# Two-sequence encoder layer: input projections, two attention mixers, gated convolutional MLP

A Trainium2 kernel in raw Bass, and a series of changes to it. Each change is traced through the code, then its result is given.

The kernel runs `N_SEQ` sequences through six phases, and each engine's `end` raises `s_phase`, on which SP's `begin` waits before it enters a later phase. SP issues the loads and the output stores, PE multiplies and transposes into PSUM, and ACT and DVE split operands into a high and a low part, so that in the projections and the MLP three matmul passes stand for one product. In the input phase eight token tiles pass through normalisation, transposition, splitting and the low-rank projections, while the weight units take turns in the single buffer `wst`. Both attention mixers and the MLP work on their own staged buffers, and `x1` holds the residual. Ordering between engines comes from counted semaphores, and inside the loop over sequences the printed waits have thresholds that grow with the sequence index.

## The inputs

The reference program's inputs, by name, type and shape:

~~~text
x_prompt: float32 [1, 1024, 1024]
x_sample: float32 [1, 1024, 1024]
g_attn: float32 [1, 1024]
w_in: float32 [1, 1024, 1952]
g_q_lora: float32 [1, 256]
w_uq: float32 [1, 256, 768]
g_kv_lora: float32 [1, 128]
w_ukv: float32 [1, 128, 1024]
g_out_a: float32 [1, 512]
g_out_b: float32 [1, 512]
w_o: float32 [1, 1024, 1024]
g_ffn: float32 [1, 1024]
w_up: float32 [1, 1024, 5632]
w_conv: float32 [1, 3, 5632]
b_conv: float32 [1, 5632]
w_down: float32 [1, 2816, 1024]
g_final: float32 [1024]
~~~

## The kernel

This version passes the check below. Parts that the changes do not touch are left out, as marked.

~~~python
from contextlib import ExitStack
import concourse.bass as bass
from concourse import mybir
ALU = mybir.AluOpType
ACT = mybir.ActivationFunctionType
AXX = mybir.AxisListType.X
F32 = mybir.dt.float32
F32R = mybir.dt.float32r
BF16 = mybir.dt.bfloat16
P = 128
N_SEQ = 2
S = 1024
D = 1024
NT = S // P
NK = D // P
HEADS = 8
HA = 64
ROT = 32
HB = HA + ROT
WA = HEADS * HA
RQ, RKV = 256, 128
RC = RQ + RKV
F = 2816
NCH = F // (2 * P)
COL = 256
EPS = 1e-6
NEG_HUGE = -1e30
MASK_W = 2 * S - P
SCALE_A = float(HA) ** -0.5
SCALE_B = float(HB) ** -0.5
U_C, U_QK, U_V = 2, 4, 2
U_IN = U_C + U_QK + U_V
U_O = D // COL
U_ALL = U_IN + U_O
KV_COLS = RKV + ROT
EV_SEQ = (U_ALL - U_C) * NT
ROT_SEQ = (2 + U_QK) * NT
PHASES = 6
ENGINES = 4
LO_CREDIT = 2
EV_CREDIT = 4
YA_CREDIT = 2
ONE = 1
def encoder_kernel(nc: bass.Bass, x_seqs, g_attn, w_in, g_q, w_uq, g_kv, w_ukv, g_out, w_o, g_ffn,
                   w_up, conv_wb, w_down, g_final, ident, stack_ident, cos_a, sin_a, cos_b, sin_b,
                   log_count, out):
    with ExitStack() as ctx:
        used = set()
        def place(name, shape, dt, offset_kb):
            return nc.alloc_sbuf_tensor_at(name, shape, dt, offset=BASE + int(offset_kb * 1024))
        def sem(name):
            return ctx.enter_context(nc.semaphore(name))
        BASE = 16512
        R_O, R_C, R_Q, R_X, R_REST = 3.5, 35.5, 67.5, 131.5, 195.5
# ... lines 55 to 115 left out
        NUQ, NUKV = HEADS * HB, HEADS * 2 * HA
# ... lines 117 to 145 left out
        pair = [ctx.enter_context(nc.psum_tensor(f"pair{i}", [P, 2 * 512], F32)) for i in range(4)]
        def bank(i):
            return pair[i // 2][:, 512 * (i % 2):512 * (i % 2) + 512]
        s_phase, s_passed = sem("phase_ended"), sem("wait_passed")
        s_idn, s_const, s_eps = sem("identity_landed"), sem("constants_landed"), sem("eps_set")
        s_x = [sem(f"x_tile_landed{i}") for i in range(2)]
        s_inw, s_gin, s_wst, s_whi, s_wlo = sem("input_tables_landed"), sem("input_gain_landed"), sem("w_unit_landed"), sem("w_hi_split"), sem("w_lo_split")
        s_ss, s_std, s_rs, s_xn = sem("squares_summed"), sem("rms_ready"), sem("rrms_ready"), sem("tile_normalised")
        s_tr, s_ahi, s_alo = sem("tile_transposed"), sem("act_hi_split"), sem("act_lo_split")
        s_mm, s_eva, s_evd = sem("unit_product_ready"), sem("unit_evicted_by_act"), sem("unit_evicted_by_dve")
        s_css, s_cstd, s_crs, s_cn = sem("c_squares"), sem("c_rms"), sem("c_rrms"), sem("c_normalised")
        s_ctr, s_chi, s_clo, s_rot = sem("c_transposed"), sem("c_hi_split"), sem("c_lo_split"), sem("rotary_products")
        s_bw, s_bhi, s_blo = sem("b_weights_landed"), sem("b_weights_hi"), sem("b_weights_lo")
        s_bmm, s_bea, s_bed = sem("b_product_ready"), sem("b_evicted_by_act"), sem("b_evicted_by_dve")
        s_logc = sem("log_count_landed")
        s_st = {n: sem(f"head_{n}_staged") for n in "qkv"}
        s_sc, s_max, s_nm, s_pr = sem("scores_ready"), sem("row_max"), sem("minus_max_ready"), sem("probs_ready")
        s_pt, s_pthi, s_ptlo = sem("probs_transposed"), sem("pt_hi_split"), sem("pt_lo_split")
        s_pv, s_ot, s_rden = sem("pv_ready"), sem("ot_evicted"), sem("rden_ready")
        s_mi, s_mihi, s_mid = sem("misc_bank_filled"), sem("misc_hi_split"), sem("misc_bank_free")
        s_vhi, s_vlo = sem("v_hi_split"), sem("v_lo_split")
        s_x1 = [sem(f"residual_landed{i}") for i in range(3)]
        s_og, s_gf2 = sem("output_gain_landed"), sem("mlp_gain_landed")
        s_ust = [sem(f"mlp_slot_landed{i}") for i in range(3)]
        s_cw = [sem(f"conv_taps_landed{b}") for b in range(4)]
        s_uhi, s_ulo = sem("mlp_w_hi_split"), sem("mlp_w_lo_split")
        s_up, s_ci, s_c0, s_cv = sem("up_ready"), sem("conv_middle"), sem("conv_left"), sem("conv_done")
        s_sg, s_h, s_hhi, s_hlo = sem("gate_silu"), sem("hidden_ready"), sem("hidden_hi"), sem("hidden_lo")
        s_dn, s_ya = sem("down_ready"), sem("down_added")
        s_uph, s_cih, s_th = sem("last_up_half_ready"), sem("conv_half_middle"), sem("conv_half_step")
        s_hp, s_hhip, s_hlop = sem("hidden_part_ready"), sem("hidden_part_hi"), sem("hidden_part_lo")
        s_warm = sem("table_loaded")
        s_gf, s_out = sem("final_gain_landed"), sem("output_written")
        block = ctx.enter_context(nc.Block())
        def await_(eng, semaphore, value):
            eng.wait_ge(semaphore, value)
            eng.sem_inc(s_passed, 1)
        def end(eng):
            eng.drain().then_inc(s_phase, 1)
        BODY = [(0, 3, "round", 3), (0, 4, "osum", 0), (0, 5, "round", 0), (0, 6, "osum", 1),
                (0, 7, "round", 1), (1, 0, "osum", 2), (1, 1, "round", 2), (1, 2, "osum", 3)]
        FIRST = 7
        PART = 3 * P
        H = S // 2
        HEAD0 = (0, 2, 3, 1)
        def steps(n, left):
            m = n * 8 + (FIRST if left else FIRST - 3)
            for off, t, use, a in BODY:
                here = left >= (1 if a == 3 else 2) if use == "round" else True
                if here or left or not off:
# ... lines 196 to 199 left out
        def _(sp):
            def begin(s, ph):
                await_(sp, s_phase, s * (PHASES * ENGINES) + (ph * ENGINES + ONE))
            w_in_v = w_in.rearrange("(k p) n -> p k n", p=P)
            w_o_v = w_o.rearrange("(k p) n -> p k n", p=P)
# ... lines 205 to 219 left out
            def load_first(row):
                sp.dma_start(xt[0][:], x_v[row]).then_inc(s_x[0], 16)
                sp.dma_start(gin[:], g_attn.partition_broadcast(P)).then_inc(s_gin, 16)
            def load_input_weights(row):
                sp.dma_start(wst[:], w_in_v[:, :, 3 * WA:3 * WA + RQ]).then_inc(s_wst, 16)
                sp.dma_start(xt[1][:], x_v[row + 1]).then_inc(s_x[1], 16)
                sp.dma_start(cosa[:], cos_a).then_inc(s_inw, 16)
                sp.dma_start(sina[:], sin_a).then_inc(s_inw, 16)
# ... lines 228 to 233 left out
            with sp.Fori(0, N_SEQ) as s:
                await_(sp, s_out, s * (16 * NT) + ONE)
                sp.dma_start(glora[:, 0:RQ], g_q.partition_broadcast(P)).then_inc(s_inw, 16)
                sp.dma_start(glora[:, RQ:RC], g_kv.partition_broadcast(P)).then_inc(s_inw, 16)
                for t in range(2, NT):
                    await_(sp, s_tr, s * (3 * NT) + t - 1)
                    sp.dma_start(xt[t % 2][:], x_v[s * NT + t]).then_inc(s_x[t % 2], 16)
                    if t in (2, 4, 6):
                        u = t // 2
                        await_(sp, s_wlo, s * U_ALL + u)
                        if u == 1:
                            sp.dma_start(wst[:, :, 0:KV_COLS], w_in_v[:, :, 3 * WA + RQ:3 * WA + RC + ROT]).then_inc(s_wst, 16)
                        else:
                            sp.dma_start(wst[:], w_in_v[:, :, (u - 2) * COL:(u - 1) * COL]).then_inc(s_wst, 16)
                with sp.Fori(2, U_QK + U_V) as j:
                    await_(sp, s_wlo, s * U_ALL + j + U_C)
                    sp.dma_start(wst[:], w_in_v[:, :, bass.ds(j * COL, COL)]).then_inc(s_wst, 16)
                for i, n in enumerate("qkv"):
                    await_(sp, s_evd, s * EV_SEQ + (2 * (i + 1) if i < 2 else 2 * i + 1) * NT + EV_CREDIT)
                    if n == "v":
                        sp.dma_start(logc[:], log_count).then_inc(s_logc, 16)
                    stage(0, va if n == "v" else qk[:, :, i * WA:(i + 1) * WA], st_a, HA, n)
                end(sp)
                def attention(mixer, src_q, src_k, src_v, dst, width):
                    n0 = s * (2 * HEADS) + mixer * HEADS
                    srcs = dict(q=(src_q, width), k=(src_k, width), v=(src_v, HA))
                    if mixer == 0:
                        await_(sp, s_mi, n0 * 8 + 4)
                    for n in "qk":
                        stage(1, srcs[n][0], dst, srcs[n][1], n)
                    if mixer == 0:
                        await_(sp, s_vlo, n0 + 1)
                    stage(1, srcs["v"][0], dst, srcs["v"][1], "v")
                    with sp.Fori(0, HEADS - 2) as h:
                        n = n0 + h
                        await_(sp, s_mi, n * 8 + (FIRST - 1))
                        stage(h + 2, srcs["q"][0], dst, srcs["q"][1], "q")
                        await_(sp, s_vlo, n + 2)
                        stage(h + 2, srcs["v"][0], dst, srcs["v"][1], "v")
                        await_(sp, s_mi, n * 8 + (FIRST + 1))
                        stage(h + 2, srcs["k"][0], dst, srcs["k"][1], "k")
                def heads_landed(mixer):
                    for n, k in (("q", 32), ("k", 32), ("v", 16)):
                        await_(sp, s_st[n], (s * (2 * HEADS) + (mixer + 1) * HEADS) * k)
                begin(s, 1)
                attention(0, qk, qk[:, :, WA:2 * WA], va, st_a, HA)
                heads_landed(0)
                sp.dma_start(uq_st[:], w_uq.rearrange("(k p) n -> p k n", p=P)).then_inc(s_bw, 16)
                sp.dma_start(ukv_st[:], w_ukv).then_inc(s_bw, 16)
                end(sp)
                begin(s, 2)
                end(sp)
                begin(s, 3)
                for n, k in (("q", 32), ("k", 32), ("v", 16)):
                    sp.sem_inc(s_st[n], k)
                for i in range(3):
                    sp.dma_start(x1[:, i, :], x_v[s * NT + i]).then_inc(s_x1[i], 16)
                sp.dma_start(gout[:], g_out.partition_broadcast(P)).then_inc(s_og, 16)
                attention(1, qb, kb, vb, st_b, HB)
                heads_landed(1)
                await_(sp, s_mi, (s * (2 * HEADS) + (2 * HEADS - 1)) * 8 + (FIRST - 3))
                await_(sp, s_vlo, s * (2 * HEADS) + 2 * HEADS)
                sp.dma_start(wost[:], w_o_v[:, :, 0:COL]).then_inc(s_wst, 16)
                end(sp)
                begin(s, 4)
                sp.dma_start(gffn[:], g_ffn.partition_broadcast(P)).then_inc(s_gf2, 16)
                for i in range(3, NT):
                    sp.dma_start(x1[:, i, :], x_v[s * NT + i]).then_inc(s_x1[i % 3], 16)
                with sp.Fori(1, U_O) as j:
                    await_(sp, s_wlo, s * U_ALL + j + U_IN)
                    sp.dma_start(wost[:], w_o_v[:, :, bass.ds(j * COL, COL)]).then_inc(s_wst, 16)
                def slot_free(u):
                    await_(sp, s_ulo, s * (6 * NCH) + u - 2)
                def load_up(b, c, slot):
                    col = (b % 2) * F + (b // 2) * P
                    sp.dma_start(ust[slot][:].rearrange("p (k n) -> p k n", k=NK),
                                 w_up_v[:, :, bass.ds(c * (2 * P) + col, P)]).then_inc(s_ust[slot], 16)
                def load_taps(b, c):
                    sp.dma_start(cw[b][:], conv_wb[:, bass.ds(c * 16 + 4 * b, 4)]).then_inc(s_cw[b], 16)
                def load_down(f, c, slot):
                    sp.dma_start(ust[slot][:], w_down[bass.ds(c * (2 * P) + f * P, P), :]).then_inc(s_ust[slot], 16)
                await_(sp, s_xn, s * (4 * NT) + 2 * NT)
                for b in range(3):
                    load_up(b, 0, b % 3)
                    load_taps(b, 0)
                end(sp)
                begin(s, 5)
                slot_free(3)
                load_up(3, 0, 0)
                load_taps(3, 0)
                sp.dma_start(gfin[:], g_final.partition_broadcast(P)).then_inc(s_gf, 16)
                with sp.Fori(0, NCH - 1) as c:
                    for k, what in enumerate(("u0", "d0", "d1", "u1", "u2", "u3")):
                        slot_free(c * 6 + 4 + k)
                        if what[0] == "u":
                            b = int(what[1])
                            load_up(b, c + 1, (4 + k) % 3)
                            await_(sp, s_cv, (s * NCH + c) * 4 + b + 1)
                            load_taps(b, c + 1)
                        else:
                            load_down(int(what[1]), c, (4 + k) % 3)
                load_first(s * (-NT) + NT)
                for f in range(2):
                    slot_free(6 * NCH - 2 + f)
                    load_down(f, NCH - 1, (6 * NCH - 2 + f) % 3)
                await_(sp, s_up, (s * NCH + NCH) * 4)
                load_input_weights(s * (-NT) + NT)
                for t in range(NT):
                    await_(sp, s_xn, s * (4 * NT) + 3 * NT + t + 1)
                    sp.dma_start(out_v[s * NT + t], x1[:, t, :]).then_inc(s_out, 16)
                end(sp)
            sp.wait_ge(s_out, N_SEQ * 16 * NT + ONE)
            for t in range(2):
                sp.wait_ge(s_x[t], 16 * (N_SEQ * NT // 2 + 1))
            sp.wait_ge(s_gin, 16 * (N_SEQ + 1))
            sp.wait_ge(s_wst, 16 * (N_SEQ * U_ALL + 1))
            sp.wait_ge(s_inw, 16 * (N_SEQ * 4 + 2))
        @block.tensor
        def _(pe):
            def product(dst, passes):
                n = len(passes)
                for i, (lhs, rhs) in enumerate(passes):
                    mm = pe.matmul(dst, lhs, rhs, start=(i == 0), stop=(i == n - 1))
                return mm
            def transpose_tile(src, dst):
                for k in range(NK):
                    tr = pe.transpose(dst[:, k * P:(k + 1) * P], src[:, k * P:(k + 1) * P], idn[:])
                tr.then_inc(s_tr, 1)
            def unit(t, whi, wlo, n, dst, at_hi, at_lo):
                tok = slice(t * P, (t + 1) * P)
                passes = []
                for k in range(NK):
                    passes += [(at_hi[:, k, tok], whi[:, k, 0:n]), (at_hi[:, k, tok], wlo[:, k, 0:n]),
                               (at_lo[:, k, tok], whi[:, k, 0:n])]
                product(dst[:, 0:n], passes).then_inc(s_mm, 1)
            pe.wait_ge(s_idn, 16)
            with pe.Fori(0, N_SEQ) as s:
                def c_transposed(tc):
                    pe.wait_ge(s_cn, s * NT + tc + 1)
                    if tc >= 1:
                        pe.wait_ge(s_clo, s * NT + tc)
                    for k in range(3):
                        tr = pe.transpose(bank(6)[:, k * P:(k + 1) * P], cr[tc % 2][:, k * P:(k + 1) * P], idn[:])
                    tr.then_inc(s_ctr, 1)
# ... lines 378 to 380 left out
                for t in range(NT):
# ... lines 382 to 385 left out
                    for u in range(U_C):
                        if t == 0:
                            pe.wait_ge(s_wlo, s * U_ALL + u + 1)
                        if t >= 2:
                            pe.wait_ge(s_eva, s * (U_C * NT) + (t - 2) * U_C + u + 1)
                        unit(t, wc_hi[u], wc_lo[u], COL if u == 0 else KV_COLS, bank((t * U_C + u) % 4), at_hi, at_lo)
                    if t >= 1:
# ... lines 393 to 419 left out
                    def scores(e, t):
                        q = slice(t * P, (t + 1) * P)
                        for half in range(2):
                            k = slice(half * 512, half * 512 + 512)
                            mm = product(pair[t % 2][:, k], score_passes(e, q, k))
                        mm.then_inc(s_sc, 1)
                    def round_(r, m, heads_staged):
                        pe.wait_ge(s_mid, m + ONE)
                        if r % 2 == 0:
                            pe.wait_ge(s_st["q" if r < 2 else "k"], heads_staged * 32)
                        (prep_q if r < 2 else prep_k)(r % 2)
# ... lines 431 to 498 left out
                def prep(dst_rows, src):
                    def go(half):
                        for i in range(4):
                            tr = pe.transpose(bank(7)[0:dst_rows, i * P:(i + 1) * P], src[:, 4 * half + i, :], idn[:])
                        tr.then_inc(s_mi, 1)
                    return go
# ... lines 505 to 536 left out
                def up_half(b, half):
                    tok = slice(half * H, half * H + H)
                    passes = []
                    for k in range(NK):
                        passes += [(wu_hi[b][:, k, :], at2_hi[:, k, tok]), (wu_hi[b][:, k, :], at2_lo[:, k, tok]),
                                   (wu_lo[b][:, k, :], at2_hi[:, k, tok])]
                    return product(pair[b % 2][:, tok], passes)
                def up(b, c, first, last=False):
                    K = (s * NCH + c) * 4 + b
# ... lines 546 to 556 left out
                def mlp_input(t):
                    pe.wait_ge(s_xn, s * (4 * NT) + 2 * NT + t + 1)
                    if t >= 2:
                        pe.wait_ge(s_alo, s * (3 * NT) + 2 * NT + t - 1)
                    transpose_tile(xn[t % 2], pair[2 + t % 2])
# ... lines 562 to 610 left out
                def next_chunk(c, last):
                    up(0, c, False)
                    down(c - 1, False)
                    for b in range(1, 4):
                        up(b, c, False, last)
# ... lines 616 to 621 left out
        def _(act):
            def squares(src, n_cols, junk_buf, col, done, j0=0):
                act.activation(junk_buf[:, j0:j0 + n_cols], src, ACT.Square, accum_out=ss[:, col:col + 1]).then_inc(done, 1)
            def rms(col, n, n_cols, done, inc=True):
                op = act.activation(sd[:, col:col + n], ss[:, col:col + n], ACT.Sqrt, bias=eps[:, 0:1], scale=1.0 / n_cols)
                if inc:
                    op.then_inc(done, 1)
            def act_hi(t, src, idx, at_hi):
                act.wait_ge(s_tr, idx + 1)
                act.copy(at_hi[:, :, t * P:(t + 1) * P], src[:].rearrange("p (k n) -> p k n", k=NK)).then_inc(s_ahi, 1)
            def load_table(func):
                act.activation(warm[:], eps[:], func).then_inc(s_warm, 1)
            act.wait_ge(s_eps, 1)
            def tile_stats(t, s):
                act.wait_ge(s_x[t % 2], s * (16 * NT // 2) + 16 * (t // 2 + 1))
                squares(xt[t % 2][:], D, junk, 2 * t, s_ss)
                act.wait_ge(s_ss, s * (4 * NT) + t + 1)
                rms(2 * t, 1, D, s_std)
            def unit_hi(i, src, dst):
                act.wait_ge(s_wst, (i + 1) * 16)
                act.copy(dst, src).then_inc(s_whi, 1)
            load_table(ACT.Sqrt)
            tile_stats(0, 0)
            unit_hi(0, wst[:], wc_hi[0][:])
            tile_stats(1, 0)
            with act.Fori(0, N_SEQ) as s:
                xb = s * (4 * NT)
                tb = s * (3 * NT)
                def w_split(u, src, dst):
                    unit_hi(s * U_ALL + u, src, dst)
                def stats(t):
                    tile_stats(t, s)
                def c_hi(tc):
                    act.wait_ge(s_ctr, s * NT + tc + 1)
                    act.copy(ct_hi[:, :, tc * P:(tc + 1) * P],
                             bank(6)[:, 0:3 * P].rearrange("p (k n) -> p k n", k=3)).then_inc(s_chi, 1)
# ... lines 658 to 660 left out
                for t in range(NT):
                    if t + 1 < NT:
                        act_hi(t + 1, pair[2], tb + t + 1, at_hi)
                    if t + 2 < NT:
                        stats(t + 2)
                    c = cr[t % 2]
                    if t >= 2:
                        act.wait_ge(s_ctr, s * NT + t - 1)
                    act.wait_ge(s_mm, s * (U_ALL * NT) + 2 * t + 1)
                    act.copy(c[:, 0:RQ], bank(2 * t % 4)[:, 0:RQ]).then_inc(s_eva, 1)
                    act.wait_ge(s_mm, s * (U_ALL * NT) + 2 * t + 2)
                    act.copy(c[:, RQ:RC + ROT], bank((2 * t + 1) % 4)[:, 0:KV_COLS]).then_inc(s_eva, 1)
                    act.wait_ge(s_eva, s * (U_C * NT) + 2 * t + 2)
                    squares(c[:, 0:RQ], RQ, junk, 16 + 2 * t, s_css)
                    squares(c[:, RQ:RC], RKV, junk, 17 + 2 * t, s_css, RQ)
                    act.wait_ge(s_css, s * (2 * NT) + 2 * t + 2)
                    rms(16 + 2 * t, 1, RQ, s_cstd)
                    rms(17 + 2 * t, 1, RKV, s_cstd)
                    if t in (3, 5):
                        w_split(t // 2 + 1, wst[:], w_hi[t // 2 - 1][:])
                    if t >= 1:
                        c_hi(t - 1)
                with act.Fori(0, U_QK // 2) as j:
                    for e in range(2):
                        act.wait_ge(s_mm, s * (U_ALL * NT) + j * (2 * NT) + (U_C + e + 1) * NT)
                        w_split(j * 2 + 4 + e, wst[:], w_hi[e][:])
                c_hi(NT - 1)
                end(act)
                def attention(mixer, hi_q, hi_k, v2, ot, prob, st, scale, pt_hi, v_first, between, near_end):
                    n0 = s * (2 * HEADS) + mixer * HEADS
                    def prob_tile(e, n, t):
                        act.wait_ge(s_nm, n * 8 + t + 1)
                        act.activation(prob[t % 2][:], pair[t % 2][:], ACT.Exp, bias=nm[:, t % 4:t % 4 + 1],
                                       scale=scale, accum_out=den[:, e, t:t + 1]).then_inc(s_pr, 1)
                    def round_(r, m, e):
                        act.wait_ge(s_mi, m + 1)
                        (hi_q if r < 2 else hi_k)(e, r % 2)
                    def v_split(e, heads_staged):
                        act.wait_ge(s_st["v"], heads_staged * 16)
                        act.copy(v2[e][:, :, 0:HA], st["v"][:]).then_inc(s_vhi, 1)
                    def first_round(i, r):
                        act.wait_ge(s_mi, n0 * 8 + i + 1)
                        (hi_q if r < 2 else hi_k)(0, r % 2, bank(4 + i))
                    def evict(n, g):
                        act.wait_ge(s_pv, n * 4 + g + 1)
                        act.copy(ot[:], bank(6)[:, 0:2 * P]).then_inc(s_ot, 1)
                    def next_probs(e, n, t, left):
                        if t + 1 < NT:
                            prob_tile(e, n, t + 1)
                        elif left:
                            prob_tile(1 - e, n + 1, 0)
                    def step(n, t):
                        for hb in range(2):
                            act.wait_ge(s_pt, n * 16 + 2 * t + hb + 1)
                            act.copy(pt_hi[t // 2 % 2][:, 4 * hb:4 * hb + 4, t % 2 * P:(t % 2 + 1) * P],
                                     bank(4 + hb).rearrange("p (k n) -> p k n", k=4)).then_inc(s_pthi, 1)
# ... lines 717 to 732 left out
                    for i, r in enumerate(HEAD0):
                        first_round(i, r)
                    act.copy(v2[0][:, :, 0:HA], v_first).then_inc(s_vhi, 1)
                    prob_tile(0, n0, 0)
                    for t in range(3):
# ... lines 738 to 746 left out
                def hi_of(dst, rows):
                    def go(e, half, src=bank(7)):
                        act.copy(dst[e][0:rows, half * 512:half * 512 + 512], src[0:rows, :]).then_inc(s_mihi, 1)
                    return go
                load_table(ACT.Exp)
                act.wait_ge(s_st["v"], s * (2 * HEADS * 16) + 16)
                def b_weights_hi():
                    act.wait_ge(s_bw, (s * 2 + 2) * 16)
                    act.copy(uq_hi[:], uq_st[:]).then_inc(s_bhi, 1)
                    act.copy(ukv_hi[:], ukv_st[:]).then_inc(s_bhi, 1)
                attention(0, hi_of(q2, P), hi_of(khh, P), v2_a, ot_a, pr_a, st_a, SCALE_A, pt_hi_a, st_a["v"][:],
                          b_weights_hi, lambda: None)
# ... lines 759 to 767 left out
                def o_stats(t):
                    act.activation(junk2[:, 0:WA], o[:, t, 0:WA], ACT.Square, accum_out=ss[:, 2 * t:2 * t + 1])
                    act.activation(junk2[:, WA:D], o[:, t, WA:D], ACT.Square, accum_out=ss[:, 2 * t + 1:2 * t + 2]).then_inc(s_ss, 1)
                    act.wait_ge(s_ss, xb + NT + t + 1)
                    rms(2 * t, 2, WA, s_std)
                load_table(ACT.Exp)
                def first_o_stats():
                    act.wait_ge(s_mid, (s * (2 * HEADS) + (2 * HEADS - 1)) * 8 + (FIRST - 3 + 1 + ONE))
                    o_stats(0)
# ... lines 777 to 789 left out
                def split(u3, slot, dst):
                    act.wait_ge(s_ust[slot], (s * (2 * NCH) + u3) * 16)
                    act.copy(dst, ust[slot][:]).then_inc(s_uhi, 1)
                def split_up(b, c_next, u3, slot):
                    split(u3, slot, wu_hi[b][:].rearrange("p k n -> p (k n)"))
                for b in range(2):
                    split_up(b, 0, 1, b)
                def x1_stats(t, base):
                    squares(x1[:, t, :], D, junk2 if base == 2 * NT else junk3, 2 * t, s_ss)
                    act.wait_ge(s_ss, xb + base + t + 1)
                    rms(2 * t, 1, D, s_std)
# ... lines 801 to 808 left out
                def conv(b, c):
                    K = (s * NCH + c) * 4 + b
# ... lines 811 to 818 left out
                def conv_half(c, half):
                    K = (s * NCH + c) * 4 + 3
# ... lines 821 to 829 left out
                def silu(f, c):
                    act.wait_ge(s_cv, (s * NCH + c) * 4 + 2 * f + 1)
                    act.activation(cg[:], cg[:], ACT.Silu).then_inc(s_sg, 1)
                def hidden_hi(f, c):
                    act.wait_ge(s_h, (s * NCH + c) * 2 + f + 1)
                    act.copy(h_hi[f][:], cv[:]).then_inc(s_hhi, 1)
                def chunk(c, first, last):
                    def next_up(b, k):
                        if not last:
                            split_up(b, c + 1, c * 2 + (4 + k) // 3 + 1, (4 + k) % 3)
# ... lines 840 to 853 left out
                    if last:
# ... lines 855 to 858 left out
                        act.wait_ge(s_h, (s * NCH + c) * 2 + 2)
                        act.copy(h_hi[1][:, PART:S], cv[:, PART:S]).then_inc(s_hhi, 1)
                    else:
                        conv(3, c)
# ... lines 863 to 879 left out
        def _(dve):
# ... lines 881 to 889 left out
            def act_lo(t, src, idx, at_hi, at_lo):
                dve.wait_ge(s_ahi, idx + 1)
                tok = slice(t * P, (t + 1) * P)
                dve.tensor_tensor(at_lo[:, :, tok], src[:].rearrange("p (k n) -> p k n", k=NK),
                                  at_hi[:, :, tok].bitcast(F32), ALU.subtract).then_inc(s_alo, 1)
            def rotate(dst, src, cos, sin, heads, width, ta, tb_, idx, done):
                h = width // 2
                bc = lambda a, n: a.unsqueeze(1).to_broadcast([P, heads, n])
                dve.tensor_tensor(ta, src, bc(cos, width), ALU.mult)
                dve.tensor_tensor(tb_[:, :, 0:h], src[:, :, h:width], bc(sin[:, 0:h], h), ALU.mult)
                dve.tensor_tensor(tb_[:, :, h:width], src[:, :, 0:h], bc(sin[:, h:width], h), ALU.mult).then_inc(s_rot, 1)
                dve.wait_ge(s_rot, idx + 1)
                dve.tensor_tensor(dst, ta, tb_, ALU.add).then_inc(done, 1)
# ... lines 903 to 907 left out
            def unit_lo(i, src, hi, lo):
                dve.wait_ge(s_whi, i + 1)
                dve.tensor_tensor(lo, src, hi.bitcast(F32), ALU.subtract).then_inc(s_wlo, 1)
            def first_tile(t, s):
                if t == 0:
                    dve.wait_ge(s_gin, (s + 1) * 16)
                normalise(xt[t][:], xt[t][:], gin[:], 2 * t, s * (4 * NT) + t)
# ... lines 915 to 918 left out
            with dve.Fori(0, N_SEQ) as s:
                xb = s * (4 * NT)
                tb = s * (3 * NT)
                def w_split(u, src, hi, lo):
                    unit_lo(s * U_ALL + u, src, hi, lo)
                def xnorm(t):
                    normalise(xt[t % 2][:], xt[t % 2][:], gin[:], 2 * t, xb + t)
                def c_lo(tc):
                    dve.wait_ge(s_chi, s * NT + tc + 1)
                    tok = slice(tc * P, (tc + 1) * P)
                    dve.tensor_tensor(ct_lo[:, :, tok], bank(6)[:, 0:3 * P].rearrange("p (k n) -> p k n", k=3),
                                      ct_hi[:, :, tok].bitcast(F32), ALU.subtract).then_inc(s_clo, 1)
                act_lo(0, pair[2], tb, at_hi, at_lo)
                w_split(1, wst[:, :, 0:KV_COLS], wc_hi[1][:], wc_lo[1][:])
                dve.wait_ge(s_inw, (s + 1) * 64)
                for t in range(NT):
                    if t + 1 < NT:
                        act_lo(t + 1, pair[2], tb + t + 1, at_hi, at_lo)
                    if t + 2 < NT:
                        xnorm(t + 2)
                    c = cr[t % 2]
                    q0 = 16 + 2 * t
                    dve.wait_ge(s_cstd, s * (2 * NT) + 2 * t + 2)
                    dve.reciprocal(rs[:, q0:q0 + 2], sd[:, q0:q0 + 2]).then_inc(s_crs, 1)
                    dve.wait_ge(s_crs, s * NT + t + 1)
                    dve.scalar_tensor_tensor(c[:, 0:RQ], c[:, 0:RQ], rs[:, q0:q0 + 1], glora[:, 0:RQ], ALU.mult, ALU.mult)
                    dve.scalar_tensor_tensor(c[:, RQ:RC], c[:, RQ:RC], rs[:, q0 + 1:q0 + 2], glora[:, RQ:RC], ALU.mult, ALU.mult)
                    rotate(krot[:, t, :].unsqueeze(1), c[:, RC:RC + ROT].unsqueeze(1), cosb[:, t, :], sinb[:, t, :], 1, ROT,
                           pra[t % 2][:, 0:ROT].unsqueeze(1), prb[t % 2][:, 0:ROT].unsqueeze(1), s * ROT_SEQ + t, s_cn)
                    if t in (3, 5):
                        w_split(t // 2 + 1, wst[:], w_hi[t // 2 - 1][:], w_lo[t // 2 - 1][:])
                    if t >= 1:
                        c_lo(t - 1)
                heads4 = lambda a: a.rearrange("p (h x) -> p h x", x=HA)
                with dve.Fori(0, U_QK // 2) as j:
                    for e in range(2):
                        for t in range(NT):
                            dve.wait_ge(s_mm, s * (U_ALL * NT) + j * (2 * NT) + (U_C + e) * NT + t + 1)
                            rotate(heads4(qk[:, t, bass.ds(j * (2 * COL) + e * COL, COL)]), heads4(bank(t % 4)[:, 0:COL]),
                                   cosa[:, t, :], sina[:, t, :], COL // HA, HA, heads4(pra[t % 2][:]), heads4(prb[t % 2][:]),
                                   s * ROT_SEQ + j * (2 * NT) + (e + 1) * NT + t, s_evd)
                        w_split(j * 2 + 4 + e, wst[:], w_hi[e][:], w_lo[e][:])
                for u in range(U_V):
                    for t in range(NT):
                        dve.wait_ge(s_mm, s * (U_ALL * NT) + (U_C + U_QK + u) * NT + t + 1)
                        dve.tensor_copy(va[:, t, u * COL:(u + 1) * COL], bank(t % 4)[:, 0:COL]).then_inc(s_evd, 1)
                c_lo(NT - 1)
                end(dve)
                def attention(mixer, lo_q, lo_k, v2, st, scale, pt_hi, pt_lo, v_first, between, near_end):
                    n0 = s * (2 * HEADS) + mixer * HEADS
                    def row_max(t, idx):
                        m, n = mx[:, t % 4:t % 4 + 1], nm[:, t % 4:t % 4 + 1]
                        sc = pair[t % 2][:]
                        if mixer == 0:
                            await_(dve, s_sc, idx + 1)
                            u0 = (NT - 1 - t) * P
                            dve.tensor_tensor_reduce(sc, sc, logc[:, u0:u0 + S], 1.0, -3e38, ALU.add, ALU.max, m).then_inc(s_max, 1)
# ... lines 976 to 980 left out
                    def round_(r, e, idx):
                        dve.wait_ge(s_mihi, idx + 1)
                        (lo_q if r < 2 else lo_k)(e, r % 2)
                    def v_split(e, idx):
                        dve.wait_ge(s_vhi, idx + 1)
                        dve.tensor_tensor(v2[e][:, :, HA:P], st["v"][:], v2[e][:, :, 0:HA].bitcast(F32), ALU.subtract).then_inc(s_vlo, 1)
                    def sums(e, g):
                        dve.reciprocal(rden[:, g % 2 * 2:g % 2 * 2 + 2], den[:, e, 2 * g:2 * g + 2]).then_inc(s_rden, 1)
# ... lines 989 to 995 left out
                    def step(n, t):
                        for hb in range(2):
                            dve.wait_ge(s_pthi, n * 16 + 2 * t + hb + 1)
                            dst = (slice(None), slice(4 * hb, 4 * hb + 4), slice(t % 2 * P, (t % 2 + 1) * P))
                            dve.tensor_tensor(pt_lo[t // 2 % 2][dst], bank(4 + hb).rearrange("p (k n) -> p k n", k=4),
                                              pt_hi[t // 2 % 2][dst].bitcast(F32), ALU.subtract).then_inc(s_ptlo, 1)
                    def body(e, n, col, left):
                        for off, t, use, a, m in steps(n, left):
# ... lines 1004 to 1019 left out
                    def first_round(i, r):
                        dve.wait_ge(s_mihi, n0 * 4 + i + 1)
                        (lo_q if r < 2 else lo_k)(0, r % 2, bank(4 + i))
# ... lines 1023 to 1027 left out
                    dve.wait_ge(s_vhi, n0 + 1)
                    dve.tensor_tensor(v2[0][:, :, HA:P], v_first, v2[0][:, :, 0:HA].bitcast(F32), ALU.subtract).then_inc(s_vlo, 1)
                    row_max(2, n0 * 8 + 2)
                    for t in range(3):
# ... lines 1032 to 1040 left out
                def lo_of(dst, hi, r0, r1):
                    def go(e, half, src=bank(7)):
                        c = slice(half * 512, half * 512 + 512)
                        dve.tensor_tensor(dst[e][r0:r1, c], src[r0:r1, :], hi[e][r0:r1, c].bitcast(F32),
                                          ALU.subtract).then_inc(s_mid, 1)
                    return go
                dve.wait_ge(s_logc, (s + 1) * 16)
                def b_weights_lo():
                    dve.wait_ge(s_bhi, s * 2 + 1)
                    dve.tensor_tensor(uq_lo[:], uq_st[:], uq_hi[:].bitcast(F32), ALU.subtract).then_inc(s_blo, 1)
                    dve.wait_ge(s_bhi, s * 2 + 2)
                    dve.tensor_tensor(ukv_lo[:], ukv_st[:], ukv_hi[:].bitcast(F32), ALU.subtract).then_inc(s_blo, 1)
                attention(0, lo_of(q2, q2, HA, P), lo_of(kll, khh, 0, P), v2_a, st_a, SCALE_A, pt_hi_a, pt_lo_a,
                          st_a["v"][:], b_weights_lo, lambda: None)
# ... lines 1055 to 1060 left out
                           s * ROT_SEQ + (1 + U_QK) * NT + t, s_bed)
                    dve.tensor_copy(by_head(kb[:, t, :], HB)[:, :, HA:HB], krot[:, t, :].unsqueeze(1).to_broadcast([P, HEADS, ROT]))
                    dve.wait_ge(s_bea, s * (2 * NT) + 2 * t + 2)
                    dve.tensor_copy(by_head(vb[:, t, :], HA), by_head(pair[2 + t % 2][:], 2 * HA)[:, :, HA:2 * HA]).then_inc(s_bed, 1)
                end(dve)
                def onorm(t):
                    if t >= 2:
                        dve.wait_ge(s_tr, tb + NT + t - 1)
                    normalise(xn[t % 2], o[:, t, :], gout, 2 * t, xb + NT + t, halves=2)
                def first_onorm():
                    dve.wait_ge(s_og, (s + 1) * 16)
                    onorm(0)
                attention(1, lo_of(ql, qh, 0, HB), lo_of(kl, kh, 0, HB), v2_b, st_b, SCALE_B, pt_hi_b, pt_lo_b,
                          vb[:, :, 0:HA], lambda: w_split(U_IN, wost[:], wo_hi[0][:], wo_lo[0][:]), first_onorm)
                onorm(1)
                end(dve)
                def add_unit(u, t):
                    if u == 0:
                        dve.wait_ge(s_x1[t % 3], (s * len(range(t % 3, NT, 3)) + t // 3 + 1) * 16)
                    dve.wait_ge(s_mm, s * (U_ALL * NT) + (U_IN + u) * NT + t + 1)
                    col = slice(u * COL, (u + 1) * COL)
                    dve.tensor_tensor(x1[:, t, col], bank(t % 4)[:, 0:COL], x1[:, t, col], ALU.add).then_inc(s_evd, 1)
                def split(u, slot, hi, lo):
                    dve.wait_ge(s_uhi, s * (6 * NCH) + u + 1)
                    dve.tensor_tensor(lo, ust[slot][:], hi.bitcast(F32), ALU.subtract).then_inc(s_ulo, 1)
                def split_up(b, u, slot):
                    split(u, slot, wu_hi[b][:].rearrange("p k n -> p (k n)"), wu_lo[b][:].rearrange("p k n -> p (k n)"))
                for t in range(NT):
                    act_lo(t, pair[2 + t % 2], tb + NT + t, at2_hi, at2_lo)
                    if t + 2 < NT:
                        onorm(t + 2)
                    if t >= 1:
                        add_unit(0, t - 1)
                    if t == 3:
                        w_split(U_IN + 1, wost[:], wo_hi[1][:], wo_lo[1][:])
                add_unit(0, NT - 1)
                w_split(U_IN + 2, wost[:], wo_hi[0][:], wo_lo[0][:])
                def xnorm2(t):
                    dve.wait_ge(s_tr, tb + (2 * NT + t - 1 if t >= 2 else 2 * NT))
                    normalise(xn[t % 2], x1[:, t, :], gffn, 2 * t, xb + 2 * NT + t)
# ... lines 1101 to 1105 left out
                for t in range(NT):
                    add_unit(2, t)
                dve.wait_ge(s_gf2, (s + 1) * 16)
                for t in range(NT):
                    add_unit(3, t)
# ... lines 1111 to 1119 left out
                def conv(b, c):
                    K = (s * NCH + c) * 4 + b
# ... lines 1122 to 1126 left out
                def hidden(f, c):
# ... lines 1128 to 1131 left out
                    dve.wait_ge(s_hhi, i + 1)
                    dve.tensor_tensor(h_lo[f][:], cv[:], h_hi[f][:].bitcast(F32), ALU.subtract).then_inc(s_hlo, 1)
                def hidden_halves(c):
                    K = (s * NCH + c) * 4 + 3
# ... lines 1136 to 1144 left out
                    dve.wait_ge(s_hhip, s + 1)
                    dve.tensor_tensor(h_lo[1][:, 0:PART], cv[:, 0:PART], h_hi[1][:, 0:PART].bitcast(F32), ALU.subtract).then_inc(s_hlop, 1)
                    dve.wait_ge(s_ci, K + 1)
                    dve.scalar_tensor_tensor(cv[:, H:S], u[:, H - 1:S - 1], left, cv[:, H:S], ALU.mult, ALU.add).then_inc(s_c0, 1)
# ... lines 1149 to 1152 left out
                    dve.wait_ge(s_hhi, i + 1)
                    dve.tensor_tensor(h_lo[1][:, PART:S], cv[:, PART:S], h_hi[1][:, PART:S].bitcast(F32), ALU.subtract).then_inc(s_hlo, 1)
                def add_down(t, c):
                    dve.wait_ge(s_dn, (s * NCH + c) * NT + t + 1)
                    dve.tensor_tensor(x1[:, t, :], pair[2 + t % 2][:], x1[:, t, :], ALU.add).then_inc(s_ya, 1)
                def chunk(c, first, last):
                    def next_up(b, k):
                        if not last:
                            split_up(b, c * 6 + 4 + k, (4 + k) % 3)
# ... lines 1162 to 1199 left out
    def rotary(width):
        half = width // 2
        inv = (np.float32(10000.0) ** (-np.arange(half, dtype=np.float32) * np.float32(2.0 / width))).astype(np.float32)
        ang = np.arange(S, dtype=np.float32)[:, None] * inv[None, :]
        cos, sin = np.cos(ang).astype(np.float32), np.sin(ang).astype(np.float32)
        per_tile = lambda a: np.ascontiguousarray(a.reshape(NT, P, width).transpose(1, 0, 2))
        return per_tile(np.concatenate([cos, cos], 1)), per_tile(np.concatenate([-sin, sin], 1))
# ... lines 1207 to 1215 left out
def kernel(x_prompt, x_sample, g_attn, w_in, g_q_lora, w_uq, g_kv_lora, w_ukv, g_out_a, g_out_b, w_o,
# ... lines 1217 to 1232 left out
    for name, v in arrays.items():
        arrays[name] = v = a(v)
        args[name] = nc.dram_tensor(f"in_{name}", v.shape, mybir.dt.from_np(v.dtype), kind="ExternalInput").ap()
    args["out"] = nc.dram_tensor("out_y", (N_SEQ * S, D), F32, kind="ExternalOutput").ap()
# ... lines 1237 to 1241 left out
~~~

## The check

Each version is built for the chip and then run in the instruction-level simulator with its race detector on. The run must end, and the outputs must be finite and agree with the reference within bounds. A version can fail by a data race (a PSUM bank conflict among them), a semaphore race, a deadlock, NaN or inf, wrong values, a read of memory that it has not written, or a refusal by the build. The simulator fills memory that was never written with NaN and refuses most reads of bytes that still belong to an earlier tile.

## Change 1, to the kernel above

~~~diff
--- before.py
+++ after.py
@@ -174,7 +174,7 @@
         s_dn, s_ya = sem("down_ready"), sem("down_added")
         s_uph, s_cih, s_th = sem("last_up_half_ready"), sem("conv_half_middle"), sem("conv_half_step")
         s_hp, s_hhip, s_hlop = sem("hidden_part_ready"), sem("hidden_part_hi"), sem("hidden_part_lo")
-        s_warm = sem("table_loaded")
+        s_warm, s_whp = sem("table_loaded"), sem("w_hi_half_split")
         s_gf, s_out = sem("final_gain_landed"), sem("output_written")
         block = ctx.enter_context(nc.Block())
         def await_(eng, semaphore, value):
@@ -296,10 +296,12 @@
                 sp.dma_start(wost[:], w_o_v[:, :, 0:COL]).then_inc(s_wst, 16)
                 end(sp)
                 begin(s, 4)
-                sp.dma_start(gffn[:], g_ffn.partition_broadcast(P)).then_inc(s_gf2, 16)
+                await_(sp, s_wlo, s * U_ALL + (U_IN + 1))
+                sp.dma_start(wost[:], w_o_v[:, :, COL:2 * COL]).then_inc(s_wst, 16)
                 for i in range(3, NT):
                     sp.dma_start(x1[:, i, :], x_v[s * NT + i]).then_inc(s_x1[i % 3], 16)
-                with sp.Fori(1, U_O) as j:
+                sp.dma_start(gffn[:], g_ffn.partition_broadcast(P)).then_inc(s_gf2, 16)
+                with sp.Fori(2, U_O) as j:
                     await_(sp, s_wlo, s * U_ALL + j + U_IN)
                     sp.dma_start(wost[:], w_o_v[:, :, bass.ds(j * COL, COL)]).then_inc(s_wst, 16)
                 def slot_free(u):
@@ -676,8 +678,11 @@
                     act.wait_ge(s_css, s * (2 * NT) + 2 * t + 2)
                     rms(16 + 2 * t, 1, RQ, s_cstd)
                     rms(17 + 2 * t, 1, RKV, s_cstd)
-                    if t in (3, 5):
-                        w_split(t // 2 + 1, wst[:], w_hi[t // 2 - 1][:])
+                    if t in (3, 6):
+                        act.wait_ge(s_wst, (s * U_ALL + t // 3 + 2) * 16)
+                        act.copy(w_hi[t // 3 - 1][:, 0:NK // 2], wst[:, 0:NK // 2]).then_inc(s_whp, 1)
+                    if t in (4, 7):
+                        act.copy(w_hi[t // 3 - 1][:, NK // 2:NK], wst[:, NK // 2:NK]).then_inc(s_whi, 1)
                     if t >= 1:
                         c_hi(t - 1)
                 with act.Fori(0, U_QK // 2) as j:
@@ -945,8 +950,15 @@
                     dve.scalar_tensor_tensor(c[:, RQ:RC], c[:, RQ:RC], rs[:, q0 + 1:q0 + 2], glora[:, RQ:RC], ALU.mult, ALU.mult)
                     rotate(krot[:, t, :].unsqueeze(1), c[:, RC:RC + ROT].unsqueeze(1), cosb[:, t, :], sinb[:, t, :], 1, ROT,
                            pra[t % 2][:, 0:ROT].unsqueeze(1), prb[t % 2][:, 0:ROT].unsqueeze(1), s * ROT_SEQ + t, s_cn)
-                    if t in (3, 5):
-                        w_split(t // 2 + 1, wst[:], w_hi[t // 2 - 1][:], w_lo[t // 2 - 1][:])
+                    if t in (3, 4, 6, 7):
+                        i, k = t // 3 - 1, slice(0, NK // 2) if t % 3 == 0 else slice(NK // 2, NK)
+                        if t % 3 == 0:
+                            dve.wait_ge(s_whp, s * 2 + i + 1)
+                        else:
+                            dve.wait_ge(s_whi, s * U_ALL + U_C + i + 1)
+                        op = dve.tensor_tensor(w_lo[i][:, k], wst[:, k], w_hi[i][:, k].bitcast(F32), ALU.subtract)
+                        if t % 3:
+                            op.then_inc(s_wlo, 1)
                     if t >= 1:
                         c_lo(t - 1)
                 heads4 = lambda a: a.rearrange("p (h x) -> p h x", x=HA)
~~~

The change splits two input-weight units in halves over tiles 3, 4, 6 and 7, signalling through a new `s_whp`, and issues the second `wost` load before the loads of `x1` tiles 3 to 7. Two things are to be checked: whether each wait on `s_x1[t % 3]` proves that its own `x1` tile has landed, and whether `s_wlo` rises only after both halves of `w_lo[i]` are written.

SP loads `x1` tiles 3 and 6 in one loop, with no wait between them, with `.then_inc(s_x1[i % 3], 16)`, so both raise `s_x1[0]`, and tile 0 has already given it 16. In the first sequence `add_unit(0, 3)` waits for (0 + 1 + 1) * 16 = 32. DVE calls it at t = 4, after `w_split(U_IN + 1, ...)`, whose `s_whi` wait rests on the second `wost` load. That load is now issued ahead of tiles 3 to 7, so its landing says nothing about tile 6. The next split, `w_split(U_IN + 2, ...)`, follows `add_unit(0, NT - 1)`.

Up to 32 increments can therefore be under way, and any 16 lift the count to 32. Eight engines that finish both tiles supply them while eight others still owe tile 3. The Trainium skill's page on DMA describes this for two DMAs sharing a semaphore. `s_x1[1]` has the same fault for tiles 4 and 7, but DVE meets that wait later.

For `s_wlo`, only the second-half subtraction carries `op.then_inc(s_wlo, 1)`, behind the first half on DVE's queue, so that place holds. The wait on `s_x1[0]` is a semaphore race.

Verdict: it fails with a semaphore race.

Result: the version failed with a semaphore race.

~~~text
SemaphoreRace: DVE (I-11373) waits for semaphore $155 residual_landed0 >= 32, which can be met by SP (I-530) (incremented it to 32) and also by SP (I-533) (incremented it to 48): on hardware the wait may pass after either.
~~~

## Change 2, to the kernel above

~~~diff
--- before.py
+++ after.py
@@ -164,7 +164,7 @@
         s_pv, s_ot, s_rden = sem("pv_ready"), sem("ot_evicted"), sem("rden_ready")
         s_mi, s_mihi, s_mid = sem("misc_bank_filled"), sem("misc_hi_split"), sem("misc_bank_free")
         s_vhi, s_vlo = sem("v_hi_split"), sem("v_lo_split")
-        s_x1 = [sem(f"residual_landed{i}") for i in range(3)]
+        s_x1 = [sem(f"residual_landed{i}") for i in range(NT)]
         s_og, s_gf2 = sem("output_gain_landed"), sem("mlp_gain_landed")
         s_ust = [sem(f"mlp_slot_landed{i}") for i in range(3)]
         s_cw = [sem(f"conv_taps_landed{b}") for b in range(4)]
@@ -174,7 +174,7 @@
         s_dn, s_ya = sem("down_ready"), sem("down_added")
         s_uph, s_cih, s_th = sem("last_up_half_ready"), sem("conv_half_middle"), sem("conv_half_step")
         s_hp, s_hhip, s_hlop = sem("hidden_part_ready"), sem("hidden_part_hi"), sem("hidden_part_lo")
-        s_warm = sem("table_loaded")
+        s_warm, s_whp = sem("table_loaded"), sem("w_hi_half_split")
         s_gf, s_out = sem("final_gain_landed"), sem("output_written")
         block = ctx.enter_context(nc.Block())
         def await_(eng, semaphore, value):
@@ -296,10 +296,12 @@
                 sp.dma_start(wost[:], w_o_v[:, :, 0:COL]).then_inc(s_wst, 16)
                 end(sp)
                 begin(s, 4)
+                await_(sp, s_wlo, s * U_ALL + (U_IN + 1))
+                sp.dma_start(wost[:], w_o_v[:, :, COL:2 * COL]).then_inc(s_wst, 16)
+                for i in range(3, NT):
+                    sp.dma_start(x1[:, i, :], x_v[s * NT + i]).then_inc(s_x1[i], 16)
                 sp.dma_start(gffn[:], g_ffn.partition_broadcast(P)).then_inc(s_gf2, 16)
-                for i in range(3, NT):
-                    sp.dma_start(x1[:, i, :], x_v[s * NT + i]).then_inc(s_x1[i % 3], 16)
-                with sp.Fori(1, U_O) as j:
+                with sp.Fori(2, U_O) as j:
                     await_(sp, s_wlo, s * U_ALL + j + U_IN)
                     sp.dma_start(wost[:], w_o_v[:, :, bass.ds(j * COL, COL)]).then_inc(s_wst, 16)
                 def slot_free(u):
@@ -676,8 +678,11 @@
                     act.wait_ge(s_css, s * (2 * NT) + 2 * t + 2)
                     rms(16 + 2 * t, 1, RQ, s_cstd)
                     rms(17 + 2 * t, 1, RKV, s_cstd)
-                    if t in (3, 5):
-                        w_split(t // 2 + 1, wst[:], w_hi[t // 2 - 1][:])
+                    if t in (3, 6):
+                        act.wait_ge(s_wst, (s * U_ALL + t // 3 + 2) * 16)
+                        act.copy(w_hi[t // 3 - 1][:, 0:NK // 2], wst[:, 0:NK // 2]).then_inc(s_whp, 1)
+                    if t in (4, 7):
+                        act.copy(w_hi[t // 3 - 1][:, NK // 2:NK], wst[:, NK // 2:NK]).then_inc(s_whi, 1)
                     if t >= 1:
                         c_hi(t - 1)
                 with act.Fori(0, U_QK // 2) as j:
@@ -1076,7 +1081,7 @@
                 end(dve)
                 def add_unit(u, t):
                     if u == 0:
-                        dve.wait_ge(s_x1[t % 3], (s * len(range(t % 3, NT, 3)) + t // 3 + 1) * 16)
+                        dve.wait_ge(s_x1[t], (s + 1) * 16)
                     dve.wait_ge(s_mm, s * (U_ALL * NT) + (U_IN + u) * NT + t + 1)
                     col = slice(u * COL, (u + 1) * COL)
                     dve.tensor_tensor(x1[:, t, col], bank(t % 4)[:, 0:COL], x1[:, t, col], ALU.add).then_inc(s_evd, 1)
~~~

The change gives each `x1` tile its own semaphore, moves the second `wost` load forward, and copies `w_hi` in halves on ACT, leaving DVE's `w_split` calls at tiles 3 and 5. Two things are to be checked: whether each `s_x1[t]` gains 16 per sequence before `add_unit` reads its tile, and whether ACT can raise `s_whi` without needing work DVE places after those `w_split` calls.

Each sequence loads every `x1` tile once, tiles 0 to 2 in phase 3 and tiles 3 to 7 in phase 4, with 16 on `s_x1[i]`. `add_unit(0, t)` waits for `(s + 1) * 16` on that same semaphore, so the first place holds.

ACT now raises `s_whi` for units 2 and 3 at t = 4 and t = 7. DVE's `w_split` at t = 3 needs 3. ACT reaches its t = 4 copy, because that copy stands before `c_hi(3)` and from DVE needs only work placed before its `w_split` at t = 3. DVE's `w_split(3, ...)` at t = 5 needs `s_whi` at 4, which ACT gives at t = 7.

Before t = 7, ACT ends t = 6 with `c_hi(5)`, which waits for `s_ctr` at 6. PE raises that in `c_transposed(5)`, which waits for `s_clo` at 5. The fifth increment is `c_lo(4)`, which DVE places after `w_split` at t = 5, and `s_clo` stands at 4. DVE waits for ACT, ACT for PE and PE for DVE, so all three stop.

Verdict: it deadlocks.

Result: the version deadlocked.

~~~text
DeadlockException: Deadlock detected!
simulate(): machine quiescent with 14 timeline(s) still parked — deadlock:
  Core 0: DVE waits for ACT, ACT waits for PE, PE waits for DVE.
  The program has branches, so an instruction said to be still to come may never run.
  Core 0: DVE is stuck at I-9236 (TensorTensor, kernel.py:915): w_hi_split (Sem110) is 3 and must be >= 4. ACT I-6963 (TensorCopy, kernel.py:644) adds 1 on each pass of its loop, and ACT is stuck in that loop at I-7202; 9 more instructions would add to it.
  Core 0: ACT is stuck at I-7202 (TensorCopy, kernel.py:658): c_transposed (Sem126) is 5 and must be >= 6. PE I-969 (Matmult, kernel.py:378) adds 1 on each pass of its loop, and PE is stuck in that loop at I-1344; 7 more instructions would add to it.
  Core 0: PE is stuck at I-1
~~~

## Change 3, to the kernel above

This one passes the check and is taken as given; later changes start from it.

~~~diff
--- before.py
+++ after.py
@@ -164,7 +164,7 @@
         s_pv, s_ot, s_rden = sem("pv_ready"), sem("ot_evicted"), sem("rden_ready")
         s_mi, s_mihi, s_mid = sem("misc_bank_filled"), sem("misc_hi_split"), sem("misc_bank_free")
         s_vhi, s_vlo = sem("v_hi_split"), sem("v_lo_split")
-        s_x1 = [sem(f"residual_landed{i}") for i in range(3)]
+        s_x1 = [sem(f"residual_landed{i}") for i in range(NT)]
         s_og, s_gf2 = sem("output_gain_landed"), sem("mlp_gain_landed")
         s_ust = [sem(f"mlp_slot_landed{i}") for i in range(3)]
         s_cw = [sem(f"conv_taps_landed{b}") for b in range(4)]
~~~

## Change 4, on top of change 3

~~~diff
--- before.py
+++ after.py
@@ -174,7 +174,7 @@
         s_dn, s_ya = sem("down_ready"), sem("down_added")
         s_uph, s_cih, s_th = sem("last_up_half_ready"), sem("conv_half_middle"), sem("conv_half_step")
         s_hp, s_hhip, s_hlop = sem("hidden_part_ready"), sem("hidden_part_hi"), sem("hidden_part_lo")
-        s_warm = sem("table_loaded")
+        s_warm, s_whp = sem("table_loaded"), sem("w_hi_half_split")
         s_gf, s_out = sem("final_gain_landed"), sem("output_written")
         block = ctx.enter_context(nc.Block())
         def await_(eng, semaphore, value):
@@ -296,10 +296,12 @@
                 sp.dma_start(wost[:], w_o_v[:, :, 0:COL]).then_inc(s_wst, 16)
                 end(sp)
                 begin(s, 4)
+                await_(sp, s_wlo, s * U_ALL + (U_IN + 1))
+                sp.dma_start(wost[:], w_o_v[:, :, COL:2 * COL]).then_inc(s_wst, 16)
+                for i in range(3, NT):
+                    sp.dma_start(x1[:, i, :], x_v[s * NT + i]).then_inc(s_x1[i], 16)
                 sp.dma_start(gffn[:], g_ffn.partition_broadcast(P)).then_inc(s_gf2, 16)
-                for i in range(3, NT):
-                    sp.dma_start(x1[:, i, :], x_v[s * NT + i]).then_inc(s_x1[i % 3], 16)
-                with sp.Fori(1, U_O) as j:
+                with sp.Fori(2, U_O) as j:
                     await_(sp, s_wlo, s * U_ALL + j + U_IN)
                     sp.dma_start(wost[:], w_o_v[:, :, bass.ds(j * COL, COL)]).then_inc(s_wst, 16)
                 def slot_free(u):
@@ -676,8 +678,11 @@
                     act.wait_ge(s_css, s * (2 * NT) + 2 * t + 2)
                     rms(16 + 2 * t, 1, RQ, s_cstd)
                     rms(17 + 2 * t, 1, RKV, s_cstd)
-                    if t in (3, 5):
-                        w_split(t // 2 + 1, wst[:], w_hi[t // 2 - 1][:])
+                    if t in (3, 6):
+                        act.wait_ge(s_wst, (s * U_ALL + t // 3 + 2) * 16)
+                        act.copy(w_hi[t // 3 - 1][:, 0:NK // 2], wst[:, 0:NK // 2]).then_inc(s_whp, 1)
+                    if t in (4, 7):
+                        act.copy(w_hi[t // 3 - 1][:, NK // 2:NK], wst[:, NK // 2:NK]).then_inc(s_whi, 1)
                     if t >= 1:
                         c_hi(t - 1)
                 with act.Fori(0, U_QK // 2) as j:
@@ -945,8 +950,15 @@
                     dve.scalar_tensor_tensor(c[:, RQ:RC], c[:, RQ:RC], rs[:, q0 + 1:q0 + 2], glora[:, RQ:RC], ALU.mult, ALU.mult)
                     rotate(krot[:, t, :].unsqueeze(1), c[:, RC:RC + ROT].unsqueeze(1), cosb[:, t, :], sinb[:, t, :], 1, ROT,
                            pra[t % 2][:, 0:ROT].unsqueeze(1), prb[t % 2][:, 0:ROT].unsqueeze(1), s * ROT_SEQ + t, s_cn)
-                    if t in (3, 5):
-                        w_split(t // 2 + 1, wst[:], w_hi[t // 2 - 1][:], w_lo[t // 2 - 1][:])
+                    if t in (3, 4, 6, 7):
+                        i, k = t // 3 - 1, slice(0, NK // 2) if t % 3 == 0 else slice(NK // 2, NK)
+                        if t % 3 == 0:
+                            dve.wait_ge(s_whp, s * 2 + i + 1)
+                        else:
+                            dve.wait_ge(s_whi, s * U_ALL + U_C + i + 1)
+                        op = dve.tensor_tensor(w_lo[i][:, k], wst[:, k], w_hi[i][:, k].bitcast(F32), ALU.subtract)
+                        if t % 3:
+                            op.then_inc(s_wlo, 1)
                     if t >= 1:
                         c_lo(t - 1)
                 heads4 = lambda a: a.rearrange("p (h x) -> p h x", x=HA)
@@ -1076,7 +1088,7 @@
                 end(dve)
                 def add_unit(u, t):
                     if u == 0:
-                        dve.wait_ge(s_x1[t % 3], (s * len(range(t % 3, NT, 3)) + t // 3 + 1) * 16)
+                        dve.wait_ge(s_x1[t], (s + 1) * 16)
                     dve.wait_ge(s_mm, s * (U_ALL * NT) + (U_IN + u) * NT + t + 1)
                     col = slice(u * COL, (u + 1) * COL)
                     dve.tensor_tensor(x1[:, t, col], bank(t % 4)[:, 0:COL], x1[:, t, col], ALU.add).then_inc(s_evd, 1)
~~~

The change splits two input-weight units in halves on both ACT and DVE, loads the second `wost` unit before `x1` tiles 3 to 7, and uses one `s_x1` semaphore per tile. Two things are to be checked: whether `s_whp` and `s_whi` cover each half of `w_hi[i]` before DVE reads it, and whether `s_x1[t]` reaches `(s + 1) * 16` only once that tile has landed.

ACT copies the first half of `w_hi[i]` at t = 3 and 6 with `s_whp`, and the second half at t = 4 and 7 with `s_whi`. DVE subtracts the first half after `s_whp` reaches `s * 2 + i + 1`, which is two increments per sequence, and the second half after `s_whi` reaches `s * U_ALL + U_C + i + 1`, which is 3 and 4 in the first sequence. Every half is copied before DVE reads it. For these two units `s_wlo` rises only with the second subtraction, so units 3 and 4 cannot overwrite `wst` early.

These waits close no circle. At each such t ACT's copy stands before `c_hi(t - 1)`, whose `c_transposed(t - 1)` needs `c_lo(t - 2)`, and DVE issues that at t - 1. ACT's `s_wst` wait at t = 6 needs the load that SP issues once DVE's subtraction at t = 4 has raised `s_wlo`.

`s_x1[t]` receives one load of 16 per sequence, so `(s + 1) * 16` needs all 16 increments of that tile. The early `wost` load keeps its guard: `U_IN + 1` is what the old loop's j = 1 awaited. Trips 2 and 3 load the other two units, so `s_wst` still gains 12 * 16 per sequence.

Verdict: it passes the check.

Result: the version passed the check.
